# A change to a kernel

A Trainium2 kernel in raw Bass. Each change is traced through the code before it is run; then its result is given, and at the end why.

## The inputs

From the reference program:

~~~python
D_MODEL = 1024
BATCH = 1
SEQ = 256
DEPTH = 2
HEAD_DIM = 64
N_ATTN_HEADS = 8
N_KV_HEADS = 2
GQA_GROUP = N_ATTN_HEADS // N_KV_HEADS
ATTN_WIDTH = N_ATTN_HEADS * HEAD_DIM
KV_WIDTH = N_KV_HEADS * HEAD_DIM
ROPE_DIM = HEAD_DIM // 4
ROPE_THETA = 500000.0
DILATED_PATTERNS = ((128, 1), (512, 4), (2048, 16))
ATTN_BLOCK = 128
SSM_HEAD_DIM = 64
SSM_HEADS = 16
SSM_INNER = SSM_HEADS * SSM_HEAD_DIM
SSM_GROUPS = 2
D_STATE = 128
CONV_WIDTH = 4
CHUNK = 128
CONV_CH = SSM_INNER + 2 * SSM_GROUPS * D_STATE
MIX_WIDTH = ATTN_WIDTH + SSM_INNER
Q_END = ATTN_WIDTH
K_END = Q_END + KV_WIDTH
V_END = K_END + KV_WIDTH
Z_END = V_END + SSM_INNER
XBC_END = Z_END + CONV_CH
IN_PROJ = XBC_END + SSM_HEADS
FFN_HIDDEN = ((8 * D_MODEL + 3 * 256 - 1) // (3 * 256)) * 256
EPS = 1e-5
DEPTH_2 = 4
N_HEADS = D_MODEL // HEAD_DIM
D_FF = 2816
NORM_EPS = 1e-6
N_MIXERS = 3
REL_BUCKETS = 32
REL_MAX_DIST = 1024
QBLK = 128
A_KV_HEADS = 2
A_WINDOW = 128
B_KV_GROUPS = 4
CMP_LEN = 32
def setup_inputs(seed=0):
    out = dict(first_inputs(seed))
    for name, value in second_inputs(seed + 1).items():
        if name != "x":
            out[name + "_2"] = value
    return out
def setup_inputs(seed=0):
    import zlib
    import numpy as np
    out = dict(_drawn_inputs(seed))
    spreads = {}
    factors = {}
    for name, (base, spread) in spreads.items():
        noise = np.random.default_rng([zlib.crc32(name.encode()), seed]).standard_normal(out[name].shape)
        drawn = base * np.exp(spread * noise) if base else spread * noise
        out[name] = __import__('jax').numpy.asarray(drawn.astype(out[name].dtype))
    for name, factor in factors.items():
        out[name] = (out[name] * factor).astype(out[name].dtype)
    return out
~~~

## The kernel

This version passes the check below. Parts that the changes do not touch are left out, as marked.

~~~python
import math
from contextlib import ExitStack
import numpy as np
import concourse.bass as bass
from concourse import mybir
F32 = mybir.dt.float32
F32R = mybir.dt.float32r
I32 = mybir.dt.int32
ALU = mybir.AluOpType
ACT = mybir.ActivationFunctionType
AX_X = mybir.AxisListType.X
P = 128
# ... lines 13 to 63 left out
    half = ROPE_DIM // 2
# ... lines 65 to 95 left out
    def __init__(self, kind, block=0, layer=0, half=0, j=0):
        self.kind, self.block, self.layer, self.half, self.j = kind, block, layer, half, j
def plan_stages():
    st = []
    for l in range(2):
        st.append(Stage("hybrid", layer=l))
# ... lines 102 to 108 left out
KINDS = {
    "hybrid": (14, 20, 4, 4),
    "A": (5, 9, 8, 8),
    "B": (15, 19, 16, 8),
    "C": (12, 16, 8, 8),
}
DUPS = {"hybrid": 2, "A": 2, "B": 2, "C": 0}
# ... lines 116 to 120 left out
OUT_SLOTS = {"hybrid": 6, "A": 4, "B": 4, "C": 4}
def build_block(nc, T, out, stages):
    a = b = mixers = units = pairs = proj = gains = dups = outs = pre = post = narrow = 0
    for k, s in enumerate(stages):
# ... lines 125 to 128 left out
        mixers += s.kind in KINDS
        narrow += s.kind in ("hybrid", "B")
        outs += s.kind != "final"
        pre += s.kind != "final"
        post += s.kind in ("A", "B", "C") or (s.kind == "ffn" and s.block == 2)
# ... lines 134 to 138 left out
        else:
            n = KINDS[s.kind]
            proj, a, units, pairs = proj + n[0] - (4 if s.kind == "B" else 0), a + n[1], units + n[2], pairs + n[3]
            gains += s.kind != "hybrid"
# ... lines 143 to 145 left out
    with ctx:
        def sb(name, shape, dt=F32):
            return ctx.enter_context(nc.sbuf_tensor(name, shape, dt))
        def sem(name):
            return ctx.enter_context(nc.semaphore(name))
# ... lines 151 to 153 left out
        xT_hi, xT_lo = xT[:, 0, :, :], xT[:, 1, :, :]
# ... lines 155 to 246 left out
        dtb, alog, dskip = (sm(32).rearrange("p (l h) -> p l h", l=2) for _ in range(3))
# ... lines 248 to 253 left out
        ones = sm(128)
        hid2, cmx, cden, gexp = shared[:, 0:128], shared[:, 128:160], shared[:, 160:192], shared[:, 192:288]
        rtab = sm(16)
        acc = ctx.enter_context(nc.psum_tensor("acc", [P, 4, 512], F32))
        gu = ctx.enter_context(nc.psum_tensor("gu", [P, 2, 512], F32))
        tp = ctx.enter_context(nc.psum_tensor("tp", [P, 2, 512], F32))
        accx = acc[:, :, :].rearrange("p (t h) n -> p t (h n)", t=NT)
        a_full = [sem("a_full0"), sem("a_full1")]
        b_full = [sem("b_full0"), sem("b_full1")]
        a_hi, a_lo, a_used = sem("a_hi"), sem("a_lo"), sem("a_used")
        b_hi, b_lo, b_used = sem("b_hi"), sem("b_lo"), sem("b_used")
        x_ready = [sem("x_ready0"), sem("x_ready1")]
        x_in = [sem("x_in0"), sem("x_in1")]
        late_loaded, loaded, rest_loaded, cols_ps, rows_ps = sem("late_loaded"), sem("loaded"), sem("rest_loaded"), sem("cols_ps"), sem("rows_ps")
        angles, setup_dve, setup_act, bias_row_ready = sem("angles"), sem("setup_dve"), sem("setup_act"), sem("bias_row_ready")
        scratch_out, spread_out, scratch_in = sem("scratch_out"), sem("spread_out"), sem("scratch_in")
        out_done, post_sq, post_part, post_sum = sem("out_done"), sem("post_sq"), sem("post_part"), sem("post_sum")
        sq_act, diag_ready, rb_ps, rb_ready, rstd_ready, rstdx_ready, rstdy_ready, rstdf_ready = sem("sq_act"), sem("diag_ready"), sem("rb_ps"), sem("rb_ready"), sem("rstd_ready"), sem("rstdx_ready"), sem("rstdy_ready"), sem("rstdf_ready")
        ssm_sq, yn_ready, yturned, yturn_hi, yturn_lo = sem("ssm_sq"), sem("yn_ready"), sem("yturned"), sem("yturn_hi"), sem("yturn_lo")
        turned, turn_hi, turn_lo, tile_lo, h_turned = sem("turned"), sem("turn_hi"), sem("turn_lo"), sem("tile_lo"), sem("h_turned")
        gate_done, hid_part, hid_scaled, hid_gate, hid_ready, hid_hi, hid_lo = sem("gate_done"), sem("hid_part"), sem("hid_scaled"), sem("hid_gate"), sem("hid_ready"), sem("hid_hi"), sem("hid_lo")
        gain_full = sem("gain_full")
# ... lines 276 to 281 stand in the diff
        rope_pe, rope_dve = sem("rope_pe"), sem("rope_dve")
        tap3, conved, silued = sem("tap3"), sem("conved"), sem("silued")
        x_turned, xdt_ready, bc_ps, bc_out = sem("x_turned"), sem("xdt_ready"), sem("bc_ps"), sem("bc_out")
        dt_neg, dt_exp, dt_one, dt_log, dt_done = sem("dt_neg"), sem("dt_exp"), sem("dt_one"), sem("dt_log"), sem("dt_done")
        row_in = [sem("row_in0"), sem("row_in1")]
        cs_ps, cs_out, decays, xdec_ready = sem("cs_ps"), sem("cs_out"), sem("decays"), sem("xdec_ready")
        row_out, row_stored, seg_ready, seg_exp, m_ready = sem("row_out"), sem("row_stored"), sem("seg_ready"), sem("seg_exp"), sem("m_ready")
        state_ps, state_out, ydiag_ps, yoff_ps, y_added = sem("state_ps"), sem("state_out"), sem("ydiag_ps"), sem("yoff_ps"), sem("y_added")
        y_ready = sem("y_ready")
        zsh_clear, zsh_full, w2_full = sem("zsh_clear"), sem("zsh_full"), sem("w2_full")
        z_ready, z_hi, z_lo = sem("z_ready"), sem("z_hi"), sem("z_lo")
        cmp_hid, hid_turned, hid_out, hid_rep = sem("cmp_hid"), sem("hid_turned"), sem("hid_out"), sem("hid_rep")
        cmp_kv, ckv_out, vcb_clear = sem("cmp_kv"), sem("ckv_out"), sem("vcb_clear")
        cmp_rows, cmp_rows_out = sem("cmp_rows"), sem("cmp_rows_out")
        cmp_s, cmp_sub, cmp_exp, cmp_p = sem("cmp_s"), sem("cmp_sub"), sem("cmp_exp"), sem("cmp_p")
        cmp_pt, cmp_pt_out = sem("cmp_pt"), sem("cmp_pt_out")
        final_sq, xg_ready = sem("final_sq"), sem("xg_ready")
        stored = sem("stored")
# ... lines 300 to 302 left out
        def slot_sources(s, i):
            w_in = {"hybrid": "w_in", "A": "a_w_in_2", "B": "b_w_in_2", "C": "c_w_in_2"}[s.kind]
            w_out = {"hybrid": "w_out", "A": "a_w_out_2", "B": "b_w_out_2", "C": "c_w_out_2"}[s.kind]
            l = s.layer if s.kind == "hybrid" else s.j if s.kind == "A" else 0
            n_proj = KINDS[s.kind][0]
            n_all = KINDS[s.kind][1]
            n_out = OUT_SLOTS[s.kind]
            if s.kind == "B" and B_SLOTS[min(i, 14)][0] == "w1":
# ... lines 311 to 320 left out
        def proj_columns(s, i):
            if s.kind == "hybrid":
# ... lines 323 to 325 left out
            if s.kind == "B":
# ... lines 327 to 334 left out
        def proj_no(s, i):
            return s.proj0 + i - (4 if s.kind == "B" and i > 7 else 0)
        def slot_words(s, i):
            return proj_columns(s, i)[1] if i < KINDS[s.kind][0] else 256
        def a_view(buf, n):
            return buf[:, n % 2, :].rearrange("p (k n) -> p k n", k=8)
        def stage_slot(n):
            for s in stages:
                if s.kind != "final" and s.a0 <= n < s.a0 + (FT if s.kind == "ffn" else KINDS[s.kind][1]):
                    return s, n - s.a0
            return None, 0
        def hi_slot_a(act, n, width=256, par=None):
            par = n % 2 if par is None else par
            act.wait_ge(a_full[par], fills(n, par, 32))
# ... lines 349 to 375 left out
        turn_others = [gu[:, 0, :], gu[:, 1, :], tp[:, 0, :], tp[:, 1, :]]
# ... lines 377 to 402 left out
        def pre_col(s):
            if s.kind == "hybrid":
                return lambda kt: col(1, 8 * s.layer + kt)
            if after_final(s):
                return lambda kt: col(1, 88 + kt)
            if s.kind == "ffn" and s.block == 1:
                return lambda kt: col(1, 16 + 8 * s.layer + kt)
            which = 2 if s.kind != "ffn" else 4 * s.half
            r = (s.layer % 2) * 48 + which * 8
            return lambda kt: col(2 + s.layer // 2, r + kt)
        def eps_of(s):
            return EPS1 if s.kind == "hybrid" or (s.kind == "ffn" and s.block == 1) or s.kind == "final" else EPS2
        def post_gain(s):
            return T["norm_g_2"][s.layer, 3 if s.kind != "ffn" else 1 + 4 * s.half]
        def after_final(s):
            return s.k > 0 and stages[s.k - 1].kind == "final"
        def wait_x(eng, s, t, h):
            if after_final(s):
                eng.wait_ge(x_ready[t], 2 * (s.k - 2) + h + 1)
            elif s.k:
# ... lines 423 to 435 stand in the diff
                for h in range(2):
                    act.wait_ge(turned, 4 * s.pre + 2 * t + h + 1)
                    if t == 0 and h == 0 and s.k == 0:
                        act.wait_ge(setup_dve, 1)
                    for kt in range(4 * h, 4 * h + 4):
                        nc.scalar.activation(xT_hi[:, kt, t * P:(t + 1) * P], turn_bank[:, t, h, kt % 4, :],
                                             ACT.Copy, scale=col(kt)).then_inc(turn_hi, 1)
                if s.k == 0 and t == 0:
                    hi_slot_a(act, 0)
                if s.kind == "ffn" and t == 0:
                    nc.scalar.activation(silu_sink, mhalf[:, 0:1], ACT.Silu)
            if s.kind == "ffn" and stages[s.k - 1].kind in KINDS:
                hi_slot_a(act, s.a0 + 1)
            for t in range(NT):
                square_x(act, s, t)
            if s.k == 0:
                hi_slot_a(act, 1)
# ... lines 453 to 465 left out
        def pre_dve(dve, s):
            col = pre_col(s)
            for h in range(2):
                dve.wait_ge(turn_hi, 16 * s.pre + 8 + 4 * h + 4)
                for kt in range(4 * h, 4 * h + 4):
                    ins = nc.vector.scalar_tensor_tensor(by_t(xT_lo[:, kt, :]), turn_bank[:, :, h, kt % 4, :],
                                                         col(kt), by_t(xT_hi[:, kt, :].bitcast(F32)), ALU.mult, ALU.subtract)
# ... lines 473 to 475 left out
        def diag_dve(dve, s):
            dve.wait_ge(rstdx_ready, 2 * s.pre + 2)
            if s.kind == "B":
# ... lines 479 to 482 left out
        def pre_tiles_dve(dve, s):
            col = pre_col(s)
            for t in range(NT):
                c = slice(t * P, (t + 1) * P)
                for h in range(2):
                    dve.wait_ge(turn_hi, 16 * s.pre + 8 * t + 4 * h + 4)
                    for kt in range(4 * h, 4 * h + 4):
                        ins = nc.vector.scalar_tensor_tensor(xT_lo[:, kt, c], turn_bank[:, t, h, kt % 4, :], col(kt),
                                                             xT_hi[:, kt, c].bitcast(F32), ALU.mult, ALU.subtract)
# ... lines 492 to 494 left out
        def rows_pe(pe, s):
            pe.wait_ge(diag_ready, s.pre + 1)
            for t in range(NT):
                mm = nc.tensor.matmul(acc[:, 0, t * P:(t + 1) * P], ones, diag[:, t, :], start=True, stop=True)
            mm.then_inc(rb_ps, 1)
        def added_norm(s):
            return not (s.kind == "hybrid" or (s.kind == "ffn" and s.block == 1))
        def wait_out(eng, s, t, c):
# ... lines 503 to 506 left out
            else:
                eng.wait_ge(a_used, s.a0 + KINDS[s.kind][1])
# ... lines 509 to 546 left out
        def first_products(pe, s, target, w_hi, w_lo):
            for part in range(3):
                if part == 1:
                    pe.wait_ge(a_lo, s.a0 + 1)
                for q in range(2):
                    if part == 2:
                        pe.wait_ge(turn_lo, 2 * s.mix_no + q + 1)
                    for kt in range(4 * q, 4 * q + 4):
                        if part == 0:
                            pe.wait_ge(turn_hi, 16 * s.pre + 8 + kt + 1)
                        for e in range(2):
                            w = (w_lo if part == 1 else w_hi)[:, kt, e * P:(e + 1) * P]
                            o, opens, closes = target(e, part)
                            mm = nc.tensor.matmul(o, w, (xT_lo if part == 2 else xT_hi)[:, kt, :],
                                                  start=(opens and part == 0 and kt == 0), stop=(closes and part == 2 and kt == KT - 1))
            return mm
        def first_tile_pe(pe, s):
            w_hi, w_lo = a_view(hi_a, s.a0), a_view(lo_a, s.a0)
            def high_x(t):
                for kt in range(KT):
                    pe.wait_ge(turn_hi, 16 * s.pre + 8 * t + kt + 1)
                    for k, w in enumerate((w_hi, w_lo)):
                        nc.tensor.matmul(gu[:, 0, t * 256:(t + 1) * 256], xT_hi[:, kt, t * P:(t + 1) * P], w[:, kt, :],
                                         start=(t == 0 and kt == 0 and k == 0), stop=False)
            def low_x(t):
                for kt in range(KT):
                    if kt % 4 == 0:
                        pe.wait_ge(tile_lo, 4 * s.ffn_no + 2 * t + kt // 4 + 1)
                    mm = nc.tensor.matmul(gu[:, 0, t * 256:(t + 1) * 256], xT_lo[:, kt, t * P:(t + 1) * P], w_hi[:, kt, :],
# ... lines 576 to 586 left out
        def turn_h_pe(pe, s):
            pe.wait_ge(hid_ready, s.b0 + 1)
            for t in range(NT):
                mm = nc.tensor.transpose(gu[:, 1, t * P:(t + 1) * P], hh32[:, 0, t * P:(t + 1) * P], ident)
            mm.then_inc(h_turned, 1)
        def ffn_in_pe(pe, s, n, m, pa, pm, second=False):
# ... lines 593 to 595 left out
            w_hi, w_lo = a_view(hi_a, pa), a_view(lo_a, pa)
            banks = (gu, tp)[pm]
            for e in range(2):
                for kt in range(KT):
                    nc.tensor.matmul(banks[:, e, :], w_hi[:, kt, e * P:(e + 1) * P], xT[:, :, kt, :], start=(kt == 0), stop=False)
# ... lines 601 to 605 left out
                for kt in range(KT):
                    mm = nc.tensor.matmul(banks[:, e, 0:256], w_lo[:, kt, e * P:(e + 1) * P], xT_hi[:, kt, :], start=False,
                                          stop=(kt == KT - 1))
            mm.then_inc(a_used, 1)
        def last_in_pe(pe, s):
# ... lines 611 to 613 left out
            w_hi, w_lo = a_view(hi_a, n), a_view(lo_a, n)
            for e in range(2):
                o, half = tp[:, e, 0:256], slice(e * P, (e + 1) * P)
                for kt in range(KT):
                    nc.tensor.matmul(o, w_hi[:, kt, half], xT_hi[:, kt, :], start=(kt == 0), stop=False)
                    nc.tensor.matmul(o, w_hi[:, kt, half], xT_lo[:, kt, :], start=False, stop=False)
                if e == 0:
                    pe.wait_ge(a_lo, n + 1)
                for kt in range(KT):
                    mm = nc.tensor.matmul(o, w_lo[:, kt, half], xT_hi[:, kt, :], start=False, stop=(kt == KT - 1))
                mm.then_inc(a_used if e else gate_done, 1)
        def down_pe(lhs_hi, lhs_lo, w_hi, w_lo, start, stop):
            for t in range(NT):
                for c in range(2):
                    for i, (l, w) in enumerate(((lhs_hi, w_hi), (lhs_hi, w_lo), (lhs_lo, w_hi))):
# ... lines 629 to 673 left out
        def ffn_tile_act(act, n, m, pa, pm, tail, ffn_no):
# ... lines 675 to 677 left out
            nc.scalar.activation(parts[:, pm, :, :], (gu, tp)[pm][:, :, 256:512], ACT.Copy).then_inc(hid_part, 1)
# ... lines 679 to 689 left out
        def first_tile_act(act, s):
            n, m = s.a0, s.b0
            act.wait_ge(a_used, n + 1)
            for t in range(NT):
                act.wait_ge(rstdx_ready, 2 * s.pre + t + 1)
                ins = nc.scalar.activation(sg[:, 0, t * P:(t + 1) * P], gu[:, 0, token_halves(t)[0]], ACT.Silu,
# ... lines 696 to 701 left out
            nc.scalar.activation(h_hi[:, 0, :], gu[:, 1, 0:256], ACT.Copy).then_inc(hid_hi, 1)
            rows_act(act, s)
            hi_slot_b(act, m + 1, 1)
        def first_tile_dve(dve, s):
# ... lines 706 to 710 left out
            up = gu[:, 0, :].rearrange("p (t e f) -> p t e f", t=NT, e=2)[:, :, 1, :]
# ... lines 712 to 716 left out
            nc.vector.tensor_tensor(h_lo[:, 0, :], gu[:, 1, 0:256], h_hi[:, 0, :].bitcast(F32), ALU.subtract).then_inc(hid_lo, 1)
# ... lines 718 to 729 left out
        def ffn_tile_dve(dve, n, m, pa, pm, tail, ffn_no):
            banks = (gu, tp)[pm]
# ... lines 732 to 748 left out
        def ffn_last_dve(dve, n, m, ffn_no, more_a):
            dve.wait_ge(gate_done, m // FT + 1)
            nc.vector.tensor_tensor(gs[:, 1, :], tp[:, 0, 0:256], rb, ALU.mult).then_inc(hid_scaled, 1)
# ... lines 752 to 756 left out
            nc.vector.tensor_tensor(hh32[:, 1, :], sg[:, 1, :], tp[:, 1, 0:256], ALU.mult).then_inc(hid_ready, 1)
# ... lines 758 to 781 left out
        def ffn_sync(sp, s):
# ... lines 783 to 790 left out
            def tile(n, m, j, pa, pm):
# ... lines 792 to 794 left out
                sp.dma_start(dst[:, :, 0:P], gate[:, :, bass.ds(j * P, P)]).then_inc(a_full[pa], 16)
                sp.dma_start(dst[:, :, P:2 * P], up[:, :, bass.ds(j * P + up0, P)]).then_inc(a_full[pa], 16)
# ... lines 797 to 819 left out
        def mixer_sync(sp, s):
            if s.kind == "B":
# ... lines 822 to 825 left out
            for i in range(KINDS[s.kind][1]):
# ... lines 827 to 830 left out
                if s.kind == "B":
# ... lines 832 to 834 left out
                for k0, width, src in slot_sources(s, i):
                    sp.dma_start(a_view(raw_a, n)[:, k0:k0 + 4, 0:width], src).then_inc(a_full[n % 2], 16)
            if s.kind != "hybrid":
                load_gain(sp, s, post_gain(s))
        def proj_modes(s):
            return {"hybrid": [{"q": "f", "kv": "m", "xbc": "f", "dt": "n"}.get(kind, "t") for kind, _ in HY_SLOTS], "A": "fmfff",
                    "B": [{"g": "n", "v": "t", "w1": "w"}.get(kind, "f") for kind, _ in B_SLOTS], "C": "fft" * 4}[s.kind]
        def proj_pe(pe, s, i):
            n, p, mode, width = s.a0 + i, proj_no(s, i), proj_modes(s)[i], slot_words(s, i)
            bank = gu[:, p % 2, :]
            w_hi, w_lo = a_view(hi_a, n), a_view(lo_a, n)
# ... lines 846 to 852 left out
            if p >= 2:
                proj_done(pe, p - 2)
            if i == 0:
                pe.wait_ge(a_hi, n + 1)
                first_products(pe, s, lambda e, part: (bank[:, e * 256:(e + 1) * 256], e == 0, e == 1), w_hi, w_lo).then_inc(a_used, 1)
# ... lines 858 to 860 left out
            for low in range(2):
                if low:
                    pe.wait_ge(a_lo, n + 1)
                for j, job in enumerate(jobs):
                    o0, c0, w = job[1:4]
                    o = bank[:, o0:o0 + (256 if job[0] == "f" else w)]
                    for kt in range(KT):
                        wh, wl = w_hi[:, kt, c0:c0 + w], w_lo[:, kt, c0:c0 + w]
                        first, last = j == 0 and kt == 0, j == len(jobs) - 1 and kt == KT - 1
                        if job[0] == "f":
                            if low:
                                mm = nc.tensor.matmul(o, wl, xT_hi[:, kt, :], start=False, stop=last)
                            else:
                                nc.tensor.matmul(o, wh, xT_hi[:, kt, :], start=first, stop=False)
                                nc.tensor.matmul(o, wh, xT_lo[:, kt, :], start=False, stop=False)
                        else:
                            t = job[4]
                            xh, xl = xT_hi[:, kt, t * P:(t + 1) * P], xT_lo[:, kt, t * P:(t + 1) * P]
                            if low:
                                mm = nc.tensor.matmul(o, xh, wl, start=False, stop=last)
                            else:
                                nc.tensor.matmul(o, xh, wh, start=first, stop=False)
                                nc.tensor.matmul(o, xl, wh, start=False, stop=False)
            mm.then_inc(a_used, 1)
        def proj_done(eng, p):
            eng.wait_ge(proj_out[p % 2], p // 2 + 1)
        def evacuate(eng, s, i, copy):
            n, p = s.a0 + i, proj_no(s, i)
            eng.wait_ge(a_used, n + 1)
            copy(gu[:, p % 2, :]).then_inc(proj_out[p % 2], 1)
        def scaled(out, bank, rows=slice(0, P)):
# ... lines 892 to 894 left out
        def by_token(out, bank, func=ACT.Copy, factor=None):
# ... lines 896 to 898 left out
        def out_ready(pe, s, k):
            if s.kind == "hybrid" and k >= 4:
# ... lines 901 to 903 left out
        def last_out_pe(pe, s):
            r = OUT_SLOTS[s.kind] - 1
            n = s.a0 + KINDS[s.kind][0] + r
# ... lines 907 to 923 left out
        def unit(s, w):
            if s.kind == "hybrid":
# ... lines 926 to 930 left out
            if s.kind == "B":
# ... lines 932 to 935 left out
        def n_units(s):
            return KINDS[s.kind][2]
        def soft_max_dve(dve, s, k):
# ... lines 939 to 950 left out
            ins.then_inc(soft_ready, 1)
        def rden_dve(dve, s, w):
# ... lines 953 to 959 left out
            if s.kind == "B":
# ... lines 961 to 966 left out
        def normalise_pool(pool, s):
            for w in range(n_units(s)):
# ... lines 969 to 975 left out
                if s.kind == "hybrid" and w == 1:
# ... lines 977 to 1009 left out
        def scored(s, p):
            if s.kind == "hybrid":
                return (p - 8) // 2 if p in (8, 10, 12, 14) else None
            if s.kind == "B":
# ... lines 1014 to 1016 left out
        def unit_slots(s, w):
            r = w // 2
            if s.kind == "hybrid":
                return (), (1,)
            if s.kind == "B":
                return (B_SLOTS.index(("q", w // 4)), B_SLOTS.index(("k", w % 2))), (13, 14)
            if s.kind == "A":
                return ((r + 1 if r else 0), 1), (1,)
            return (3 * r, 3 * r + 1), (3 * r + 2,)
        turn_flat = tp[:, :, :].rearrange("p b c -> p (b c)")[:, 0:768]
        def score_banks(s, w):
            late = w > last_early(s)
            if s.kind == "hybrid":
                return acc[:, 0, :], acc[:, 1, :]
            return (gu[:, 0, :], gu[:, 1, :]) if late else (acc[:, 2 * (w % 2), :], acc[:, 2 * (w % 2) + 1, :])
        def last_early(s):
            return {"A": 4, "B": 5}.get(s.kind, n_units(s) - 1)
        def woven_scores_pe(pe, s, w):
            g = s.unit0 + w
# ... lines 1036 to 1045 stand in the diff
                pe.wait_ge(rope_dve, 3 * s.layer + 2 + w // 2)
                if w >= 1:
                    pe.wait_ge(soft_ready, g)
            elif w > last_early(s):
                proj_done(pe, proj_no(s, KINDS[s.kind][0] - 2))
                proj_done(pe, proj_no(s, KINDS[s.kind][0] - 1))
                pe.wait_ge(soft_ready, g)
            elif w >= 2:
                pe.wait_ge(soft_ready, g - 1)
            q = qT1 if s.kind == "hybrid" else qT2
            for t in (1, 0):
                for hh in range(2):
                    r = slice(64 * hh, 64 * hh + 64)
                    bank = score_banks(s, w)[hh][:, 128:384] if t else score_banks(s, w)[hh][:, 0:128]
                    mm = nc.tensor.matmul(bank, q[r, u, t * P:(t + 1) * P], kt[r, 0:(t + 1) * P], start=True, stop=True)
# ... lines 1061 to 1066 stand in the diff
            if s.kind == "B":
                pe.wait_ge(cmp_pt_out, 2)
                if w >= 3:
                    pe.wait_ge(o_lo, s.pair0 + (w - 1) // 2)
            elif w >= 1:
                pe.wait_ge(o_lo, s.pair0 + w)
            for hh in range(2):
                for t in range(NT):
                    nc.tensor.transpose(tp[:, 0, hh * 256 + t * P:hh * 256 + (t + 1) * P],
                                        probs[g % 3][:, hh, t * P:(t + 1) * P], ident)
            for hh in range(2):
                mm = nc.tensor.transpose(tp[:, 1, hh * P:(hh + 1) * P], probs[g % 3][:, hh, 256:384], ident)
            mm.then_inc(pt_whole, 1)
        def woven_values_pe(pe, s, w):
            g = s.unit0 + w
            pair = (w - 1, w) if s.kind == "B" else (w,)
            for i in unit_slots(s, w)[1]:
                proj_done(pe, proj_no(s, i))
            pe.wait_ge(pt_act, g + 1)
            for j in pair:
                v, probs_t = unit(s, j)[3][0], probT[:, (s.unit0 + j) % 2, :]
                for t in range(NT):
                    for hh in range(2):
                        c, r = unit(s, j)[3][1 + hh], slice(64 * hh, 64 * hh + 64)
                        cols_t = slice(512 + hh * P, 512 + (hh + 1) * P) if t else slice(hh * 256, (hh + 1) * 256)
                        mm = nc.tensor.matmul(tp[r, 1, 256 + t * P:512], v[:, t, c:c + HD], probs_t[:, cols_t],
                                              start=(j == pair[0] and t == 0), stop=(t == 1 and s.kind != "B"))
            if s.kind == "B":
                u = w // 2
                q = slice(64 * (u % 2), 64 * (u % 2) + 64)
                mm = nc.tensor.matmul(tp[:, 1, 256:512], vcb[q, u // 2, :, :], pcT[q, u // 2, :], start=False, stop=True)
            mm.then_inc(o_ready, 1)
        def middle_pe(pe, s, p):
            if scored(s, p - 3) is not None and s.kind != "B":
                woven_values_pe(pe, s, scored(s, p - 3))
            if scored(s, p) is not None:
                woven_scores_pe(pe, s, scored(s, p))
            if s.kind == "hybrid":
                ssm_middle_pe(pe, s, p)
        def end_pe(pe, s, p):
            if scored(s, p - 2) is not None:
                woven_turn_pe(pe, s, scored(s, p - 2))
            if s.kind == "hybrid":
                ssm_end_pe(pe, s, p)
            if s.kind == "B":
# ... lines 1112 to 1114 left out
        def narrow_proj_pe(pe, s, i):
            n, p, width = s.a0 + i, proj_no(s, i), slot_words(s, i)
            o = gu[0:width, p % 2, 0:256]
            w_hi, w_lo = a_view(hi_a, n), a_view(lo_a, n)
            pe.wait_ge(a_lo, n + 1)
            proj_done(pe, p - 2)
            for e in range(2):
                for kt in range(4 * e, 4 * e + 4):
                    if kt == 4 * e + 2:
                        middle_pe(pe, s, 2 * i + e)
                    wh, wl = w_hi[:, kt, 0:width], w_lo[:, kt, 0:width]
                    nc.tensor.matmul(o, wh, xT_hi[:, kt, :], start=(kt == 0), stop=False)
                    nc.tensor.matmul(o, wh, xT_lo[:, kt, :], start=False, stop=False)
                    mm = nc.tensor.matmul(o, wl, xT_hi[:, kt, :], start=False, stop=(kt == KT - 1))
                if e == 1:
                    mm.then_inc(a_used, 1)
                end_pe(pe, s, 2 * i + e)
        def narrow_copy_act(act, s, i, staged):
            width = slot_words(s, i)
            act.wait_ge(a_used, s.a0 + i + 1)
            nc.scalar.activation(staged[0:width, :], gu[0:width, proj_no(s, i) % 2, 0:256], ACT.Copy).then_inc(narrow_out, 1)
        def narrow_turned_bank(s, i):
            width = slot_words(s, i)
            return gu[:, proj_no(s, i) % 2, 256:256 + 2 * width].rearrange("p (t c) -> p t c", t=NT)
        def narrow_turn_pe(pe, s, i, staged):
            width = slot_words(s, i)
            pe.wait_ge(narrow_out, s.narrow + 1)
            for t in range(NT):
                mm = nc.tensor.transpose(narrow_turned_bank(s, i)[:, t, :], staged[0:width, t * P:(t + 1) * P],
                                         ident[0:width, 0:width])
            mm.then_inc(narrow_turned, 1)
# ... lines 1146 to 1151 stand in the diff
            w_hi, w_lo = a_view(hi_a, n)[:, :, 0:width], a_view(lo_a, n)[:, :, 0:width]
            pe.wait_ge(a_hi, n + 1)
# ... lines 1154 to 1159 stand in the diff
                    if mode == "f":
                        wh = w_hi[:, kt, half]
                        nc.tensor.matmul(o, wh, xT_hi[:, kt, :], start=(kt == 0), stop=False)
                        nc.tensor.matmul(o, wh, xT_lo[:, kt, :], start=False, stop=False)
                    else:
                        nc.tensor.matmul(o, xT_hi[:, kt, half], w_hi[:, kt, :], start=(kt == 0), stop=False)
                        nc.tensor.matmul(o, xT_lo[:, kt, half], w_hi[:, kt, :], start=False, stop=False)
                if e == 0:
                    pe.wait_ge(a_lo, n + 1)
                for kt in range(KT):
                    if mode == "f":
                        mm = nc.tensor.matmul(o, w_lo[:, kt, half], xT_hi[:, kt, :], start=False, stop=(kt == KT - 1))
                    else:
                        mm = nc.tensor.matmul(o, xT_hi[:, kt, half], w_lo[:, kt, :], start=False, stop=(kt == KT - 1))
                if e == 1:
                    mm.then_inc(a_used, 1)
                end_pe(pe, s, 2 * i + e)
        def woven_out_pe(pe, s, r):
            i = KINDS[s.kind][0] + r
            n = s.a0 + i
            if s.kind == "hybrid" and r >= 2:
# ... lines 1181 to 1184 left out
            if r == 0 and s.kind == "hybrid":
                pe.wait_ge(y_added, 3 * s.layer + 2)
            elif r == 0:
                pe.wait_ge(soft_ready, s.unit0 + last_early(s) + 1)
            for e in range(2):
                out_slice_pe(pe, s, r, e, 2 * i + e)
        def out_slice_pe(pe, s, r, e, p):
            n = s.a0 + KINDS[s.kind][0] + r
            k = 2 * r + e
            for t in range(NT):
                if t:
                    middle_pe(pe, s, p)
                for c in range(2):
                    w = slice(e * D + c * 512, e * D + (c + 1) * 512)
                    l_hi, l_lo = oT_hi[:, k, t * P:(t + 1) * P], oT_lo[:, k, t * P:(t + 1) * P]
                    w_hi, w_lo = hi_a[:, n % 2, w], lo_a[:, n % 2, w]
                    nc.tensor.matmul(acc[:, 2 * t + c, :], l_hi, w_hi, start=(k == 0), stop=False)
                    nc.tensor.matmul(acc[:, 2 * t + c, :], l_hi, w_lo, start=False, stop=False)
                    mm = nc.tensor.matmul(acc[:, 2 * t + c, :], l_lo, w_hi, start=False, stop=False)
# ... lines 1204 to 1206 left out
        def ac_pe(pe, s):
            pre_pe(pe, s)
            n_proj = KINDS[s.kind][0]
# ... lines 1210 to 1219 left out
        def ac_act(act, s):
            evac = evac_A if s.kind == "A" else evac_C
            n_proj, n_all = KINDS[s.kind][0], KINDS[s.kind][1]
            pre_act(act, s)
            rows_act(act, s)
            for i in range(1, n_all):
                for h in range(2):
# ... lines 1227 to 1231 left out
                    if s.kind == "A" and p == 4:
                        proj_done(act, s.proj0 + 1)
# ... lines 1234 to 1245 left out
        def values_act(act, s, u):
            act.wait_ge(o_ready, s.pair0 + u + 1)
            nc.scalar.activation(oT_hi[:, u, :], tp[:, 1, 256:512], ACT.Copy).then_inc(o_hi, 1)
        def exp_act(act, s, w):
            g = s.unit0 + w
            b, prob = g % 2, probs[g % 3]
            act.wait_ge(soft_ready, g + 1)
# ... lines 1253 to 1260 left out
        def ac_dve(dve, s):
            evac = evac_A if s.kind == "A" else evac_C
            n_proj, n_all = KINDS[s.kind][0], KINDS[s.kind][1]
# ... lines 1264 to 1285 left out
        def values_dve(dve, s, u):
            dve.wait_ge(o_hi, s.pair0 + u + 1)
            nc.vector.tensor_tensor(oT_lo[:, u, :], tp[:, 1, 256:512], oT_hi[:, u, :].bitcast(F32),
                                    ALU.subtract).then_inc(o_lo, 1)
        def woven_soft_dve(dve, s, w):
# ... lines 1291 to 1293 left out
            at = 0 if s.kind == "hybrid" else 2 * (w % 2)
            scores = gu[:, :, 0:384] if late else acc[:, at:at + 2, 0:384]
# ... lines 1296 to 1320 left out
                a, b = (slice(0, 64), slice(64, 128)) if e == 0 else (slice(64, 128), slice(0, 64))
                tiles = slice(4 * r + e, 4 * r + 4, 2)
                sp.dma_start(kT2[b, tiles, :], kT2[a, tiles, :]).then_inc(done, 16)
        def copies_B(sp, s, i):
            if i == 4:
                proj_done(sp, s.proj0)
                sp.wait_ge(zsh_clear, 1)
                shift_rows(sp, 0)
            if i == 6:
                proj_done(sp, s.proj0 + 1)
                sp.wait_ge(z_ready, 1)
                shift_rows(sp, 1)
            if i == 14:
                proj_done(sp, proj_no(s, 11))
                copy_keys(sp, 0, k_dup)
            if i == 15:
                proj_done(sp, proj_no(s, 12))
                copy_keys(sp, 1, k_dup2)
# ... lines 1339 to 1344 stand in the diff
            for low in range(2):
                if low:
                    pe.wait_ge(a_lo, n + 1)
                for kk in range(8):
                    j = 8 * q + kk
                    c = slice(64 * (j % 4), 64 * (j % 4) + 64)
                    xh, xl = oT_hi[:, 4 * m + j // 4, c], oT_lo[:, 4 * m + j // 4, c]
                    wh, wl = a_view(hi_a, n)[:, kk, :], a_view(lo_a, n)[:, kk, :]
                    if low:
                        mm = nc.tensor.matmul(o, xh, wl, start=False, stop=(j == CJ - 1))
                    else:
                        nc.tensor.matmul(o, xh, wh, start=(j == 0), stop=False)
                        nc.tensor.matmul(o, xl, wh, start=False, stop=False)
            mm.then_inc(a_used, 1)
        def compress_pe(pe, s, p):
            if p == 17:
                hid_turn_pe(pe)
            if p == 18:
# ... lines 1363 to 1391 left out
        def cmp_scores_pe(pe, s):
            for kind, r in B_SLOTS:
                if kind == "q":
                    proj_done(pe, proj_no(s, B_SLOTS.index((kind, r))))
# ... lines 1396 to 1409 left out
        def cmp_turn_pe(pe):
            pe.wait_ge(cmp_p, 1)
            for g in range(BG):
                for t in range(NT):
                    mm = nc.tensor.transpose(tp[:, g // 2, 256 * (g % 2) + t * P:256 * (g % 2) + (t + 1) * P],
# ... lines 1415 to 1417 left out
        def b_pe(pe, s):
            pre_pe(pe, s)
            for i in range(KINDS["B"][0]):
# ... lines 1421 to 1428 left out
            for p in range(30, 45):
# ... lines 1430 to 1435 left out
                if k % 2 == 0:
                    pe.wait_ge(a_lo, s.a0 + KINDS["B"][0] + k // 2 + 1)
                if k == 0:
                    pe.wait_ge(soft_ready, s.unit0 + last_early(s) + 1)
# ... lines 1440 to 1449 left out
        def b_act(act, s):
            pre_act(act, s)
            rows_act(act, s)
            for p in b_steps():
# ... lines 1454 to 1469 left out
                if p in (12, 16):
                    m = (p - 12) // 4
                    act.wait_ge(a_used, s.a0 + p // 2)
                    nc.scalar.activation(hidt[0:64, m, :], tp[0:64, m, 0:256], ACT.Gelu_apprx_tanh).then_inc(cmp_hid, 1)
# ... lines 1474 to 1492 left out
                if p == 24:
                    act.wait_ge(cmp_sub, 1)
                    pv = pc.rearrange("p (a c) -> p a c", c=32)[:, :, 0:16]
                    nc.scalar.activation(pv, pv, ACT.Exp).then_inc(cmp_exp, 1)
                if p == 27:
                    for q in range(2):
                        act.wait_ge(cmp_pt, q + 1)
                        nc.scalar.activation(pcT[:, 2 * q:2 * q + 2, :], tp[:, q, :].rearrange("p (g t) -> p g t", g=2),
# ... lines 1501 to 1537 left out
        def compress_dve(dve, s, p):
# ... lines 1539 to 1563 left out
            if p == 24:
                proj_done(dve, proj_no(s, 10))
# ... lines 1566 to 1581 left out
        def cmp_soft_dve(dve):
# ... lines 1583 to 1596 left out
            ins.then_inc(cmp_sub, 1)
# ... lines 1598 to 1632 left out
        def rot_pe(pe, s, r):
            proj_done(pe, s.proj0 + r)
            if r == 2:
                pe.wait_ge(rope_dve, 3 * s.layer + 1)
# ... lines 1637 to 1645 left out
        def ssm_end_pe(pe, s, p):
            if p == 8:
                narrow_turn_pe(pe, s, 3, dt_cols)
            if p == 11:
                cumsum_pe(pe, s)
            if p == 20:
                bc_pe(pe, s)
            if p == 22:
                turn_x_pe(pe, s, 0, tp[:, 0:2, :])
            if p == 23:
                turn_x_pe(pe, s, 1, acc[:, 2:4, :])
            if p == 24:
                states_pe(pe, s)
            if p == 25:
                within_chunk_pe(pe, s, 0, acc[:, 0:2, :])
            if p == 27:
                within_chunk_pe(pe, s, 1, tp[:, 0:2, :])
            if p == 30:
                turn_y_pe(pe, s.layer)
        def cumsum_pe(pe, s):
            pe.wait_ge(dt_done, s.layer + 1)
            pe.wait_ge(rope_dve, 3 * s.layer + 3)
            for c in range(NT):
                nc.tensor.matmul(acc[:, 2, 16 * c:16 * c + 16], C("triu"), da[:, 16 * c:16 * c + 16], start=True, stop=True)
            nc.tensor.matmul(acc[:, 2, 32:48], ones, da[:, 0:16], start=True, stop=True)
            for c in range(NT):
                mm = nc.tensor.matmul(acc[0:16, 3, c * P:(c + 1) * P], da[:, 16 * c:16 * c + 16], C("triu"), start=True, stop=True)
            mm.then_inc(cs_ps, 1)
        def bc_pe(pe, s):
            L = s.layer
            pe.wait_ge(silued, 6 * L + 2)
            pe.wait_ge(cs_out, L + 1)
            pe.wait_ge(row_out, L + 1)
            pe.wait_ge(soft_ready, s.unit0 + 4)
            for g in range(SSM_GROUPS):
                nc.tensor.transpose(acc[:, 2, g * P:(g + 1) * P], conv[:, 8 + g, 0:P], ident)
            for c in range(NT):
                for g in range(SSM_GROUPS):
                    mm = nc.tensor.matmul(acc[:, 3, (2 * c + g) * P:(2 * c + g + 1) * P], conv[:, 8 + g, c * P:(c + 1) * P],
                                          conv[:, 10 + g, c * P:(c + 1) * P], start=True, stop=True)
            mm.then_inc(bc_ps, 1)
        def turn_x_pe(pe, s, c, banks):
# ... lines 1688 to 1694 left out
        def states_pe(pe, s):
# ... lines 1696 to 1698 left out
            for g in range(SSM_GROUPS):
                mm = nc.tensor.matmul(tp[:, g, :], btok[:, g, :], xdec[:, g * 512:(g + 1) * 512], start=True, stop=True)
# ... lines 1701 to 1718 left out
        def hybrid_act(act, s):
# ... lines 1720 to 1722 left out
            for i in range(1, KINDS[s.kind][1]):
                for h in range(2):
# ... lines 1725 to 1737 left out
                    if p == 6:
                        act.wait_ge(rope_dve, 3 * L + 1)
# ... lines 1740 to 1774 left out
                    if p == 25:
                        act.wait_ge(state_ps, L + 1)
                        nc.scalar.activation(st0, tp[:, :, :].rearrange("p g n -> p (g n)"), ACT.Copy).then_inc(state_out, 1)
# ... lines 1778 to 1788 left out
        def tap_act(act, s, i, r):
            proj_done(act, s.proj0 + i)
# ... lines 1791 to 1814 left out
        def hybrid_dve(dve, s):
# ... lines 1816 to 1819 left out
            for i in range(1, KINDS[s.kind][1]):
                for h in range(2):
# ... lines 1822 to 1873 left out
                    if p == 28:
                        add_y_dve(dve, s, 1)
                        for j in range(10, 14):
                            proj_done(dve, s.proj0 + j)
# ... lines 1878 to 1890 left out
        def rope_dve_(dve, s, r):
# ... lines 1892 to 1905 left out
            ins.then_inc(rope_dve, 1)
# ... lines 1907 to 1931 left out
        def softplus_low_dve(dve, s):
            proj_done(dve, s.proj0 + HY_SLOTS.index(("dt", 0)))
# ... lines 1934 to 1972 left out
        def scale_x_dve(dve, s, c):
            L = s.layer
            dve.wait_ge(x_turned, 2 * L + c + 1)
            banks = (tp[:, 0:2, :] if c == 0 else acc[:, 2:4, :]).rearrange("p g n -> p (g n)")
# ... lines 1977 to 1982 left out
        def add_y_dve(dve, s, c):
            dve.wait_ge(ydiag_ps, 2 * s.layer + c + 1)
            banks = (acc[:, 0:2, :] if c == 0 else tp[:, 0:2, :]).rearrange("p g n -> p (g n)")
# ... lines 1986 to 2049 left out
            yield const[:, 0:P], T["constants"][:, 0:P]
            yield rows[0:16, 1, :], T["norm_mix"].rearrange("l (k c) -> (l k) c", c=P)
        def rest_loads():
            yield const[:, P:KEPT_COLS], T["constants"][:, P:KEPT_COLS]
            yield rows[16:32, 1, :], T["norm_ffn"].rearrange("l (k c) -> (l k) c", c=P)
            yield rows[32:48, 1, :], T["ssm_norm"].rearrange("l (k c) -> (l k) c", c=P)
            yield rows[48:80, 1, :], T["b_cmp_pos_2"][0].rearrange("m (j l) d -> (m j) (l d)", l=2)
            yield rows[80:88, 1, :], T["final_norm"].rearrange("(k c) -> k c", c=P)
            yield rows[0:96, 0, :], T["conv_w"].rearrange("l t (k c) -> (l t k) c", c=P)
            yield rows[96:120, 0, :], T["conv_b"].rearrange("l (k c) -> (l k) c", c=P)
            for i in range(2):
                yield rows[0:96, 2 + i, :], T["norm_g_2"][2 * i:2 * i + 2].rearrange("l g (k c) -> (l g k) c", c=P)
        def late_loads():
            yield setup_const, T["constants"][:, KEPT_COLS:CONST_COLS]
            yield posb.bitcast(I32), T["positions"][0].partition_broadcast(P)
            for dst, name in ((dtb, "dt_bias"), (alog, "a_log"), (dskip, "d_skip"), (sinks, "a_sinks_2")):
                yield dst, T[name].partition_broadcast(P)
            yield rtab[0:NBUCKET, :], T["rel_bias_2"]
# ... lines 2068 to 2073 stand in the diff
            pe.wait_ge(rest_loaded, 16 * REST_LOADS)
            for k, r in enumerate(ROWS):
                mm = nc.tensor.transpose(tp[:, 0, k * P:k * P + r], rows[0:r, k, :], ident[0:r, 0:r])
            mm.then_inc(cols_ps, 1)
        def bias_row_pe(pe):
            pe.wait_ge(late_loaded, 16 * LATE_LOADS)
# ... lines 2080 to 2086 stand in the diff
        def columns_dve(dve):
            dve.wait_ge(cols_ps, 2)
            for k, r in enumerate(ROWS):
                c = 16 if k == 1 else 0
                ins = nc.vector.tensor_copy(cols[:, k, c:r], tp[:, 0, k * P + c:k * P + r])
            ins.then_inc(setup_dve, 1)
            dve.drain()
        def angles_dve(dve):
            dve.wait_ge(late_loaded, 16 * LATE_LOADS)
            posf, ang = setup_t[:, 0, :], setup_t[:, 1, :]
            nc.vector.tensor_tensor(cols[:, 1, 88:96], cols[:, 1, 80:88], cols[:, 2, 0:8], ALU.mult)
            nc.vector.tensor_copy(posf, posb.bitcast(I32))
            nc.vector.tensor_scalar(nsinks, sinks, -1.0, None, ALU.mult)
            dve.drain()
            nc.vector.tensor_scalar(ang, posf, C("invf"), None, ALU.mult)
            dve.drain()
            two_pi = (6.28125, 0.0019340515136719, 1.2556659146e-6)
            nc.vector.tensor_scalar(setup_t[:, 3, :], ang, math.pi / 2, None, ALU.add)
# ... lines 2105 to 2116 left out
        def bias_row_dve(dve):
            dve.wait_ge(rows_ps, 1)
            nc.vector.memset(bias_row[0:NH, 384:640 - A_WINDOW], NEG)
            nc.vector.tensor_tensor(bias_row[0:NH, 0:384], tp[0:NH, 1, 0:384], C("future", NH), ALU.add)
# ... lines 2121 to 2130 left out
        def _(sp):
            for t in range(NT):
                sp.dma_start(x[:, t, :], T["x"][0, t * P:(t + 1) * P, :]).then_inc(x_in[t], 16)
            for s in stages:
                {"ffn": ffn_sync, "final": final_sync}.get(s.kind, mixer_sync)(sp, s)
# ... lines 2136 to 2142 left out
        def _(pool):
            for s in stages:
# ... lines 2145 to 2157 left out
                if s.kind in KINDS:
                    normalise_pool(pool, s)
                if s.kind == "hybrid":
# ... lines 2161 to 2169 left out
        def _(act):
# ... lines 2171 to 2174 left out
            for s in stages:
                if s.kind == "final":
                    continue
                {"ffn": ffn_act, "hybrid": hybrid_act, "B": b_act}.get(s.kind, ac_act)(act, s)
        @block.vector
        def _(dve):
            setup_dve_(dve)
            for s in stages:
                {"ffn": ffn_dve, "final": final_dve, "hybrid": hybrid_dve, "B": b_dve}.get(s.kind, ac_dve)(dve, s)
        @block.tensor
        def _(pe):
            setup_pe(pe)
            for s in stages:
# ... lines 2188 to 2190 left out
                {"ffn": ffn_pe, "hybrid": hybrid_pe, "B": b_pe}.get(s.kind, ac_pe)(pe, s)
# ... lines 2192 to 2205 left out
~~~

## The check

Each version is built for the chip and then run in the instruction-level simulator with its race detector on. The run must end, and the outputs must be finite and agree with the reference within bounds. A version can fail by a data race, a semaphore race, a deadlock, NaN or inf, wrong values, a read of memory that it has not written, or a refusal by the build. The simulator fills memory that was never written with NaN and refuses most reads of bytes that still belong to an earlier tile.

## Change 1, to the kernel above

~~~diff
--- before.py
+++ after.py
@@ -276,6 +276,7 @@
         proj_out = [sem("proj_out0"), sem("proj_out1")]
         k_dup, k_dup2 = sem("k_dup"), sem("k_dup2")
         narrow_out, narrow_turned = sem("narrow_out"), sem("narrow_turned")
+        ones_set = sem("ones_set")
         score_ready, soft_ready, exp_ready, rden_ready, prob_ready = sem("score_ready"), sem("soft_ready"), sem("exp_ready"), sem("rden_ready"), sem("prob_ready")
         pt_whole, pt_act = sem("pt_whole"), sem("pt_act")
         o_ready, o_hi, o_lo = sem("o_ready"), sem("o_hi"), sem("o_lo")
@@ -423,13 +424,22 @@
                 eng.wait_ge(x_ready[t], 2 * (s.k - 1) + h + 1)
             elif h == 0:
                 eng.wait_ge(x_in[t], 16)
+        def idle_products(n, o):
+            for _ in range(n):
+                nc.tensor.matmul(o, ones, ones, start=True, stop=True)
         def pre_pe(pe, s, tiles=range(NT)):
             for t in tiles:
+                if t and s.k and s.kind in KINDS:
+                    idle_products(4, gu[:, 1, 0:128])
                 for h in range(2):
                     wait_x(pe, s, t, h)
                     for kt in range(4 * h, 4 * h + 4):
                         mm = nc.tensor.transpose(turn_bank[:, t, h, kt % 4, :], x[:, t, kt * P:(kt + 1) * P], ident)
                     mm.then_inc(turned, 1)
+            if s.k == 0:
+                idle_products(16, gu[:, 1, 0:128])
+                pe.wait_ge(a_full[0], 32)
+                idle_products(12, gu[:, 1, 0:128])
         def pre_act(act, s):
             col = pre_col(s)
             for t in range(NT):
@@ -1036,10 +1046,11 @@
             u, _, kt, _, _ = unit(s, w)
             for i in unit_slots(s, w)[0]:
                 proj_done(pe, proj_no(s, i))
+            if s.kind == "B" and w == 0:
+                pe.wait_ge(cmp_sub, 1)
+                idle_products(8, acc[:, 0, 384:512])
             if DUPS[s.kind] and w == 0:
                 pe.wait_ge(k_dup, 16 * (s.dup0 + DUPS[s.kind]))
-            if s.kind == "B" and w == 0:
-                pe.wait_ge(cmp_sub, 1)
             if s.kind == "B" and w == 1:
                 pe.wait_ge(k_dup2, 32)
             if s.kind == "hybrid":
@@ -1061,6 +1072,12 @@
             mm.then_inc(score_ready, 1)
         def woven_turn_pe(pe, s, w):
             g = s.unit0 + w
+            if s.kind == "B" and w == 3:
+                proj_done(pe, proj_no(s, 13))
+                idle_products(8, gu[:, proj_no(s, 13) % 2, 0:128])
+            if s.kind == "B" and w == 15:
+                pe.wait_ge(soft_ready, g + 1)
+                idle_products(8, gu[:, 0, 384:512])
             pe.wait_ge(prob_ready, g + 1)
             if g >= 1:
                 pe.wait_ge(pt_act, g)
@@ -1146,6 +1163,8 @@
         def narrow_evac_act(act, s, i, copy):
             act.wait_ge(narrow_turned, s.narrow + 1)
             copy(narrow_turned_bank(s, i)).then_inc(proj_out[proj_no(s, i) % 2], 1)
+        def repeated(s, p):
+            return {11: 3, 17: 6}.get(p, 0) if s.kind == "hybrid" else 0
         def woven_proj_pe(pe, s, i):
             n, p, mode, width = s.a0 + i, proj_no(s, i), proj_modes(s)[i], slot_words(s, i)
             bank = gu[:, p % 2, :]
@@ -1154,6 +1173,11 @@
             proj_done(pe, p - 2)
             for e in range(2):
                 o, half = bank[:, e * 256:e * 256 + width], slice(e * P, (e + 1) * P)
+                again = repeated(s, 2 * i + e)
+                for kt in range(again):
+                    wh = w_hi[:, kt, half]
+                    nc.tensor.matmul(o, wh, xT_hi[:, kt, :], start=(kt == 0), stop=False)
+                    nc.tensor.matmul(o, wh, xT_lo[:, kt, :], start=False, stop=(kt == again - 1))
                 for kt in range(KT):
                     if kt == 6:
                         middle_pe(pe, s, 2 * i + e)
@@ -1339,6 +1363,8 @@
         def w1_pe(pe, s, i):
             m, q = B_SLOTS[i][1] // 2, B_SLOTS[i][1] % 2
             n = s.a0 + i
+            if q == 0:
+                idle_products(12, tp[:, m, 256:384])
             pe.wait_ge(z_lo, m + 1)
             pe.wait_ge(a_hi, n + 1)
             o = tp[0:64, m, 0:256]
@@ -2068,6 +2094,8 @@
         FIRST_LOADS, REST_LOADS, LATE_LOADS = 2, 9, 7
         ROWS = (120, 88, 96, 96)
         def setup_pe(pe):
+            pe.wait_ge(ones_set, 1)
+            idle_products(16, gu[:, 1, 0:128])
             pe.wait_ge(loaded, 16 * FIRST_LOADS)
             nc.tensor.transpose(tp[:, 1, 0:16], rows[0:16, 1, :], ident[0:16, 0:16]).then_inc(cols_ps, 1)
         def columns_pe(pe):
@@ -2080,7 +2108,7 @@
             nc.tensor.matmul(tp[0:NH, 1, 0:384], rtab[0:NBUCKET, :], C("bucket", NBUCKET), start=True, stop=True).then_inc(rows_ps, 1)
         def setup_dve_(dve):
             nc.vector.memset(mhalf, -0.5)
-            nc.vector.memset(ones, 1.0)
+            nc.vector.memset(ones, 1.0).then_inc(ones_set, 1)
             dve.wait_ge(cols_ps, 1)
             nc.vector.tensor_copy(cols[:, 1, 0:16], tp[:, 1, 0:16]).then_inc(setup_dve, 1)
             lo_slot_a(dve, 0)
~~~

### Trace

**Step 1. Hunks in order.**
- H1: new semaphore `ones_set`.
- H2: `idle_products(n, o)`, fp32 `ones` times `ones`, start and stop both set. `pre_pe` emits 4 into `gu[:, 1, 0:128]` before tile 1 when `s.k` and a mixer kind. At `s.k == 0` it emits 16, waits `a_full[0]` 32, emits 12.
- H3: B, w=0: the `cmp_sub` wait moves ahead of `k_dup`, then 8 into `acc[:, 0, 384:512]`.
- H4: B turn, w=3: `proj_done` of slot 13, 8 into that slot's gu bank. w=15: `soft_ready` g+1, 8 into `gu[:, 0, 384:512]`.
- H5, H6: hybrid steps 11 and 17 repeat 3 and 6 k-tiles into `o`.
- H7: `w1_pe`, q=0: 12 into `tp[:, m, 256:384]`, before `z_lo`.
- H8: `setup_pe` waits `ones_set` 1, emits 16 into gu bank 1.
- H9: the memset of `ones` increments `ones_set`.

**Step 2. Operands.** `ones = sm(128)` is already a stationary operand in `rows_pe` and `cumsum_pe`, so K and M are 128. As moving operand it gives N=128, matching each 128-column target: 512 B inside one bank. TensorE reads SBUF and writes fp32 PSUM, which is legal. Nothing reads the idle results. The printed semaphore list stays under the 256 on the core, of which some are reserved.

**Step 3. `ones` before first read.** Could PE read NaN? The only writer is `nc.vector.memset(ones, 1.0).then_inc(ones_set, 1)`, and PE's first instruction is `pe.wait_ge(ones_set, 1)`. DVE reaches the memset with only the `mhalf` memset ahead of it and no wait on PE. Its next line waits on `cols_ps`, which PE sends later. No cycle, and the read is covered. The `ones_set` wait has a single increment, 0 to 1.

**Step 4. `pre_pe` at k=0.** Can the `a_full[0]` wait block for ever? Slot 0 is loaded by SP with two DMAs of 16, giving 32. ACT's `hi_slot_a(act, 0)` waits on the same fill, after `turned` for tile 0, whose increments PE has issued before this wait. Lines 827 to 830 are left out; a wait there for slot 0 on PE work after this point would be a fault, but ACT needs slot 0 before any projection exists. Could increments from slot 2 satisfy the wait wrongly? Slot 2 reuses raw buffer 0, which may be refilled only after the slot 0 conversion, and that follows the value 32. The first 32 can come only from slot 0.

Does gu bank 1 hold live data? Setup transposes go to `tp`. The first projection opens gu bank 0. Slot 1 opens bank 1 later on the same queue, with its own start. MATMULs complete in program order on TensorE, so these writes are ordered.

**Step 5. `pre_pe` for later mixers.** Is `turn_bank` possibly in gu? Its definition is left out. Evidence: `wait_x` admits half h of tile t on that half's `x_ready`, fitting `acc` banks 2t+h, and `first_tile_pe` writes gu bank 0 before `pre_tiles_dve` has read the turned tile 1. The latter would damage a gu turn bank, so bank 0 is not in it, and the four t,h banks match `acc`. The last readers of gu from the preceding ffn: ACT's `parts` copy and DVE's reads for the hidden products, which precede `hid_ready`; down products need that, and `x_ready[0]` needs the down products. PE has waited on `x_ready[0]`, both halves, before t=1. Where `square_x` puts its unused output is not printed; a PSUM sink in gu would matter, and no printed line shows one.

**Step 6. H3.** Does moving the waits lose one? Both `cmp_sub` and `k_dup` still precede the score products. The idle products write bank 0 of `acc`, columns 384 to 511, after `cmp_sub`, the wait that already guards scores in bank 0 at 0 to 383. `k_dup` guards duplicated keys in `kT2`, which `ones` does not touch. Bits of bank 0 are cleared, but no group is open there: out products start after `soft_ready` for w=5, and the score groups open and close per instruction. `cmp_sub` comes from `cmp_soft_dve`, which depends on `cmp_scores_pe`; the old order waited for it at this same place. No new cycle.

**Step 7. H4, w=3.** Could `proj_done` of slot 13 come before that projection is issued, a deadlock? `scored` for B is left out. The existing wait `o_lo >= pair0 + (w - 1)//2` gives pair0+1 at w=3. That needs `o_ready` of pair (0,1), from `woven_values_pe`, which itself waits `proj_done` for slots 13 and 14. So for the existing turn to complete, PE must already have passed that wait in program order. The new wait is therefore met on arrival. Bank: proj_no(13) = proj0+9; slot 14 is in the other bank and also evacuated. Late scores begin at w=6. Could score 6 already be in gu? `end_pe` at step p turns `scored(p-2)`; turn 3 pairs with at most score 5 if units come one per step. Even with a late score present, columns 0 to 127 would matter, so this rests on the spacing. Steps 30 to 44 and sixteen units agree with one unit per step.

**Step 8. H4, w=15.** Score 15 sits in gu 0:384 of both banks. DVE reads it in `woven_soft_dve`, and `ins.then_inc` on the last op raises `soft_ready`. Does ACT's exp read PSUM afterwards? Late scores reuse the same gu banks after `soft_ready >= g` alone, so exp cannot need them. `prob_ready` g+1, waited next, already follows `soft_ready` g+1. Columns 384:512 have no reader. No bank conflict.

**Step 9. H5, H6.** Step 11 is i=5, e=1; step 17 is i=8, e=1. Slot 3 is dt, slot 1 kv, 10 to 13 are awaited together late as z, leaving 4 to 9 as xbc, mode "f", width 256. `w_hi[:, kt, 128:256]` against `xT_hi` of 256 columns fills `bank[:, 256:512]`. The first repeat has start set; for step 11, kt 0..2 with stop at kt=2, for 17, kt 0..5. The true loop then starts at kt=0 with start set and overwrites: no double sum. The start clears the bits of the e=0 half too, but that half is complete and its data stays. `a_hi` and `proj_done(p - 2)` are already waited. The slot 3 turned columns in gu bank 1 are evacuated before slot 5, by `proj_done` of slot 3.

**Step 10. H7.** Slots 4 to 7 are w1, by `act.wait_ge(a_used, s.a0 + p // 2)` at p=12 and 16. For q=0, m=0, the write precedes `z_lo` 1: does anything still read tp bank 0? The last ffn products read by `hid_ready` are ordered through `x_ready`. In stage B up to slot 4 the printed PE code puts nothing in tp. For m=1, bank 1 is used while ACT's Gelu reads `tp[0:64, 0]`, a different bank. The accumulating group over two slots opens after the q=0 idles, and q=1 emits none, so no open group loses its bits. `hid_turn_pe` comes at p=17, after slot 6.

**Step 11. Weighing.** No fault is found. The riskiest new access is the B w=3 write into slot 13's gu bank; its wait closes through `o_lo` and `woven_values_pe`'s own `proj_done`. Remaining doubt lies in unseen lines: the sink of `square_x` and early tp users in stage B. The forecast is that it passes.

Verdict before the run: it passes the check (chance of passing: 88 in 100).

### Result

The version passed the check. It also gave the right result on a Trainium2 chip.

## Why change 1 passed

A near version failed with a data race:

~~~text
PsumBankConflict: PSUM bank conflict (core 0): DVE READ(acc) and the earlier PE WRITE(acc) both use PSUM bank 0, partitions 0-31, and nothing orders them: the earlier instruction is PE instruction #364 and engine DVE is only synchronized with PE instructions through #333.
Prior Instruction I-8131 :  PE Matmult wait:S[proj_out1]>=1 out=[dt.float32@acc_set+384:[[2048, 128], [1, 128]]] in=[dt.float32@small_set+663:[[807, 128], [1, 128]], dt.float32@small_set+663:[[807, 128], [1, 128]]] start_tensor_calc=True stop_tensor_calc=True tile_size=(128, 128) tile_position=(0, 0) 
[cut]
~~~

From that version to this one (the hunks that bear on the fault; one other is left out):

~~~diff
--- before.py
+++ after.py
@@ -1073,6 +1073,10 @@
         def woven_turn_pe(pe, s, w):
             g = s.unit0 + w
-            if s.kind == "B" and w in (3, 15):
-                idle_products(8, acc[:, 0, 384:512] if w == 3 else gu[:, 0, 384:512])
+            if s.kind == "B" and w == 3:
+                proj_done(pe, proj_no(s, 13))
+                idle_products(8, gu[:, proj_no(s, 13) % 2, 0:128])
+            if s.kind == "B" and w == 15:
+                pe.wait_ge(soft_ready, g + 1)
+                idle_products(8, gu[:, 0, 384:512])
             pe.wait_ge(prob_ready, g + 1)
             if g >= 1:
@@ -1096,6 +1100,4 @@
             for i in unit_slots(s, w)[1]:
                 proj_done(pe, proj_no(s, i))
-            if s.kind == "hybrid" and w in (0, 3):
-                idle_products(16 if w else 8, acc[:, 0, 384:512])
             pe.wait_ge(pt_act, g + 1)
             for j in pair:
@@ -1162,4 +1164,6 @@
             act.wait_ge(narrow_turned, s.narrow + 1)
             copy(narrow_turned_bank(s, i)).then_inc(proj_out[proj_no(s, i) % 2], 1)
+        def repeated(s, p):
+            return {11: 3, 17: 6}.get(p, 0) if s.kind == "hybrid" else 0
         def woven_proj_pe(pe, s, i):
             n, p, mode, width = s.a0 + i, proj_no(s, i), proj_modes(s)[i], slot_words(s, i)
@@ -1170,4 +1174,9 @@
             for e in range(2):
                 o, half = bank[:, e * 256:e * 256 + width], slice(e * P, (e + 1) * P)
+                again = repeated(s, 2 * i + e)
+                for kt in range(again):
+                    wh = w_hi[:, kt, half]
+                    nc.tensor.matmul(o, wh, xT_hi[:, kt, :], start=(kt == 0), stop=False)
+                    nc.tensor.matmul(o, wh, xT_lo[:, kt, :], start=False, stop=(kt == again - 1))
                 for kt in range(KT):
                     if kt == 6:
@@ -1681,7 +1690,6 @@
                 turn_y_pe(pe, s.layer)
         def cumsum_pe(pe, s):
+            pe.wait_ge(dt_done, s.layer + 1)
             pe.wait_ge(rope_dve, 3 * s.layer + 3)
-            idle_products(4, acc[:, 0, 384:512])
-            pe.wait_ge(dt_done, s.layer + 1)
             for c in range(NT):
                 nc.tensor.matmul(acc[:, 2, 16 * c:16 * c + 16], C("triu"), da[:, 16 * c:16 * c + 16], start=True, stop=True)
~~~

The easiest break is an idle product in a PSUM bank that another engine is still reading. The near run shows it. Its PE Matmult has `ones` on both sides, writes acc+384 and carries `proj_out1>=1`. This fits `woven_values_pe` for hybrid w=0 in layer 0: `unit_slots` gives slot 1, and `proj_done` of p=1 waits `proj_out[1]` for 1//2+1 = 1.

Values run at `scored(s, p - 3)`. So w=0 is scored at step 8 and its values come at 11, while w=1 was scored at 10 into `acc` banks 0 and 1. Likely DVE's softmax of w=1 was the reader. Columns 384:512 miss its 0:384, but the conflict is by bank, as the message reports and the Trainium skill's PSUM page states.

This version takes products at steps 11 and 17 from the projection's own k-tiles, into `o` in the open gu bank. That bank is guarded by `proj_done(pe, p - 2)`, and the true loop restarts with `start=(kt == 0)`. The acc idles in `cumsum_pe` are gone. B's w=3 idle moves to slot 13's gu bank behind `proj_done`; its w=15 idle waits `soft_ready` g+1. The one acc idle left, for B w=0, follows `cmp_sub`.

The trace in hindsight. The forecast was right. Steps 6 to 9 decided it, by tying each idle bank to the wait that ends its last reader. Step 7 rested partly on a guess: "Steps 30 to 44 and sixteen units agree with one unit per step" covers fifteen steps, and B's `scored` is left out. Its `o_lo` argument for the new wait needs no such spacing. Step 5 inferred `turn_bank` and left the `square_x` sink open; step 10 relied on unprinted early tp users. The pass settles these doubts for the simulator's run, and the chip run gave the right result. The trace did not discuss why steps 11 and 17 use repeated projection products rather than idle ones in `acc`.

To carry over. When filler matmuls are added to keep TensorE busy, check for each one which engine may still be reading any column of the target bank, and which wait already passed on the PE queue covers that reader.
